# A change to a kernel

A Trainium2 kernel in raw Bass. Each change is traced through the code before it is run; then its result is given, and at the end why.

## The inputs

From the reference program:

~~~python
D_MODEL = 2048
BATCH = 1
SEQ = 256
DEPTH = 1
GRID_W = 64
CTX_LEN = 256
EPS = 1e-6
POOL_GROUPS = 4
POOL_WINDOWS = (2, 4, 8, 16)
POOL_W = D_MODEL // 2
POOL_GC = POOL_W // POOL_GROUPS
POOL_OUT = D_MODEL // POOL_GROUPS
FOUR_GROUPS = 4
FOUR_W = D_MODEL // 2
FOUR_GC = FOUR_W // FOUR_GROUPS
D_SSD = D_MODEL
HEAD_DIM = 64
SSD_HEADS = D_SSD // HEAD_DIM
SSD_GROUPS = 4
HEADS_PER_GROUP = SSD_HEADS // SSD_GROUPS
D_STATE = 128
CONV_W = 5
CHUNK = 128
D_FF = ((8 * D_MODEL // 3 + 255) // 256) * 256
XBC = D_SSD + 2 * SSD_GROUPS * D_STATE
SSD_IN = XBC + 2 * SSD_HEADS
Z_OFF = SSD_IN
POOL_OFF = Z_OFF + D_SSD
FOUR_OFF = POOL_OFF + POOL_W
GATE_OFF = FOUR_OFF + FOUR_W
N_IN = GATE_OFF + 3 * D_MODEL
HG_HEADS = 8
HG_DK = 128
HG_DV = 128
HG_WIDTH = HG_HEADS * HG_DV
HG_CHUNK = 32
ATT_HEADS = 8
ATT_KV_HEADS = 2
HEAD_DIM_2 = 128
ATT_WIDTH = ATT_HEADS * HEAD_DIM_2
WINDOW = 128
ATT_BLOCK = 128
ROPE_THETA = 10000.0
D_MIX = HG_WIDTH + ATT_WIDTH
N_MOD = 6
def setup_inputs(seed=0):
    out = dict(first_inputs(seed))
    for name, value in second_inputs(seed + 1).items():
        if name != "x":
            out[name + "_2"] = value
    return out
def setup_inputs(seed=0):
    import zlib
    import numpy as np
    out = dict(_drawn_inputs(seed))
    spreads = {}
    factors = {'ctx': 5.317,
     'c_ctx': 5.081,
     'b_ada': 4.435,
     'norm_mix_w': 3.353,
     'norm_ffn_w': 3.632,
     'conv_b': 24.079,
     'd_skip': 200.0,
     'ssd_norm_w': 6.153,
     'pool_scale': 6.631,
     'ctx_2': 4.243,
     'b_mod_2': 5.572,
     'norm_mix_g_2': 6.013,
     'norm_ffn_g_2': 3.948,
     'hg_norm_g_2': 7.739,
     'q_norm_g_2': 8.0,
     'k_norm_g_2': 8.0,
     'attn_sink_2': 8.0}
    for name, (base, spread) in spreads.items():
        noise = np.random.default_rng([zlib.crc32(name.encode()), seed]).standard_normal(out[name].shape)
        drawn = base * np.exp(spread * noise) if base else spread * noise
        out[name] = __import__('jax').numpy.asarray(drawn.astype(out[name].dtype))
    for name, factor in factors.items():
        out[name] = (out[name] * factor).astype(out[name].dtype)
    return out
~~~

## The kernel

This version passes the check below. Parts that the changes do not touch are left out, as marked.

~~~python
from contextlib import ExitStack
import concourse.bass as bass
from concourse import mybir
ALU = mybir.AluOpType
ACT = mybir.ActivationFunctionType
AX = mybir.AxisListType
F32 = mybir.dt.float32
F32R = mybir.dt.float32r
P = 128
D = 2048
KT = D // P
T = 256
FF = 5632
FT = FF // P
HF = FT // 2
# ... lines 16 to 21 stand in the diff
WAYS = 4
SMALL = {}
def _small(name, n):
    SMALL[name] = (sum(w for _, w in SMALL.values()), n)
for _n, _w in [("b_ada", 96), ("norm_mix_w", 16), ("norm_ffn_w", 16), ("conv_w", 120), ("conv_b", 24),
               ("d_skip", 32), ("ssd_norm_w", 16), ("pool_scale", 16), ("final_norm_w", 16), ("c", 16),
               ("c_ctx", 16), ("b_mod_2", 96), ("norm_mix_g_2", 16),
               ("norm_ffn_g_2", 16), ("hg_lb_2", 32), ("hg_norm_g_2", 1), ("q_norm_g_2", 1),
               ("k_norm_g_2", 1), ("attn_sink_2", 8), ("a_log", 1), ("dt_bias", 1)]:
    _small(_n, _w)
NSMALL = sum(w for _, w in SMALL.values())
QT = KT // 4
FIRST = ("dt", 0), ("conv", 16), ("conv", 17), ("conv", 18), ("conv", 19), ("conv", 0)
FIRST_BANK = 7, 0, 1, 2, 5, 6
NST = 8
EARLY = 1, 1, 1, 2, 2, 2, 2, 5
WIDTH = {"w_first": len(FIRST) * QT * P, "w_in_s": 2048, "w_in_t": 2048, "w_pool": 1024, "w_fourier": 1024, "w_ssd_out": 2048,
         "w_out": 2048, "w_ffn_gu": 2048, "w_ffn_down": 2816, "w_in2_i": 2048, "w_in2_s": 2048, "w_in2_v": 2048,
         "w_out_2": 1024, "w_gu_2": 2048, "w_down_2": 2816}
class Tile:
    def __init__(self, kind, idx, n, total, ring, bank=None):
        self.kind, self.idx, self.n, self.total, self.ring, self.last, self.bank = kind, idx, n, total, ring, None, bank
CONDS = {(0, 2): 2, (0, 5): 2, (1, 0): 2, (1, 2): 1, (1, 5): 2}
def mod_stage(layer, j):
    return (layer, j) if (layer, j) in CONDS else (layer, 2 if j > 1 else 0)
class Plan:
    def __init__(self):
        self.beats, self.pieces, self.tiles = [], [], {}
        self.jobs, self.posts, self.turns = [], [], False
        self.pace, self.flow = [2.0, 5.0], [0.0, 0.0]
        self.back, self.modded, self.cond = iter(()), set(), {}
        self.lins, self.aux = "lin3", "aux_b"
# ... lines 54 to 72 left out
        while (layer, j) not in self.modded:
# ... lines 74 to 118 left out
def mods(s, layer, js):
# ... lines 120 to 126 left out
    for j, half in order:
# ... lines 128 to 140 left out
        for m in range(KT):
# ... lines 142 to 154 left out
def startup(s):
    tiles = []
    for (kind, idx), bank in zip(FIRST, FIRST_BANK):
        s.tiles[kind, idx] = Tile(kind, idx, 512, KT, None, bank)
# ... lines 159 to 201 left out
def schedule():
# ... lines 203 to 284 left out
    def ffn(layer, gu, down, before, late):
# ... lines 286 to 314 left out
    ffn(0, "w_ffn_gu", "w_ffn_down", before0, late0)
# ... lines 316 to 403 left out
    for m in range(16):
        s.lin("res", ("out2b", m), [("w_out_2", m, 1)], T)
# ... lines 406 to 410 left out
    ffn(1, "w_gu_2", "w_down_2", before1, lambda: None)
# ... lines 412 to 416 left out
    def up(self, name, *key, n=1):
        self.count[name] = self.count.get(name, 0) + n
        self.table[(name, *key)] = self.count[name]
        self.last[self.engine] = name, self.count[name]
        return self.sems[name], n
    def at(self, name, *key):
        if name == "fence":
            return [x for n, v in self.table[("fence", *key)].values() for x in (self.sems[n], v)] if not self.dry else []
        if self.dry:
            return self.sems[name], 0
        return self.sems[name], self.table[(name, *key)]
    def fence(self, i):
        self.table.setdefault(("fence", i), {})[self.engine] = self.last[self.engine]
class Blank:
# ... lines 431 to 434 left out
    rearrange = bitcast = unsqueeze = to_broadcast = _none
class Buf:
    def __init__(self, t, sem=None, after=None):
        self.t, self.sem, self.holder, self.after = t, sem, None, after
class Slots:
    def __init__(self, marks):
        self.where, self.before, self.left, self.marks = {}, {}, {}, marks
    def claim(self, buf, *key):
        if key not in self.where:
            self.where[key], self.before[key] = buf, buf.holder
            buf.holder = key
        return self.where[key].t
    def take(self, ring, *key):
        if key not in self.where:
            ring.append(ring.pop(0))
            self.claim(ring[-1], *key)
        return self.where[key].t
    def buf(self, *key):
        return Blank() if self.marks.dry and key not in self.where else self.where[key].t
    def sem(self, *key):
        return "raw0" if self.marks.dry and key not in self.where else self.where[key].sem
    def free(self, *key, by):
        self.left[key] = by if isinstance(by, list) else [by]
    def freed(self, *key):
        held = self.before[key]
        marks = self.left.get(held) if held else ([self.where[key].after] if self.where[key].after else [])
        if self.marks.dry:
            return []
        return [x for m in marks for x in self.marks.at(*m)]
# ... lines 464 to 466 left out
    def wait_ge(self, *pairs):
        for sem, value in zip(pairs[::2], pairs[1::2]):
            if value > self.seen.get(id(sem), 0):
                self.e.wait_ge(sem, value)
                self.seen[id(sem)] = value
# ... lines 472 to 482 left out
            made = on[beat[0]](*beat[1:])
            if made is None:
                continue
            live[beat] = made
        next(live[beat], None)
def build(nc, A, out):
    ctx = ExitStack()
    with ctx:
        program(nc, A, out, ctx)
SEMS = ("small_in cst_in x_in ctx_in raw0 raw1 raw2 raw3 st0 st1 st2 st3 st4 st5 st6 st7 w0 w1 poolm_in dft1_in dft2_in xres_in "
        "rc_in rs_in cond0 cond1 am_in stored zero hi lo used pool_mm ada_pe ada_sum rms_pe tr_pe dt_pe ssd_pe pf_pe hg_pe at_pe "
        "sum_p sum_v init_v ada_v mod_v start_v conv_v dt_v ssd_v pf_v merge_v res_v norm_v ffn_v hg_v at_v mat_v "
        "cond_a silu_a start_a sq_a conv_a tok_a dt_a ssd_a z_a pf_a gate_a norm_a ffn_a val_a hg_a at_a").split()
def program(nc, A, out, ctx):
    def sb(name, n, dt=F32, stack=ctx):
        return stack.enter_context(nc.sbuf_tensor(name, [P, n], dt))
    M = Marks()
    for name in SEMS:
        M.sems[name] = ctx.enter_context(nc.semaphore(f"s_{name}"))
    up, at = M.up, M.at
    S = Slots(M)
    raw_t = [sb(f"raw{i}", PIECE)[:, :] for i in range(NRAW)]
    raws = [Buf(t, f"raw{i}") for i, t in enumerate(raw_t)]
    splits = [Buf((sb(f"whi{i}", PIECE, F32R)[:, :], sb(f"wlo{i}", PIECE, F32R)[:, :])) for i in range(NSPLIT)]
    small = sb("small", NSMALL)
    cst = sb("cst", 5 * P)
    ident, ones, triF, triB, rotm = (cst[:, i * P:(i + 1) * P] for i in range(5))
    modv = sb("modv", 2 * 8 * 16)
    mv = modv[:, :].rearrange("p (l j k) -> p l j k", l=2, j=8)
    hT = [sb(f"hT{i}", 16 * 512, F32R)[:, :].rearrange("p (k n) -> p k n", k=16) for i in range(2)]
    res = sb("res", 16 * T)
    xR = res[:, :].rearrange("p (k n) -> p k n", k=16)
# ... lines 515 to 520 stand in the diff
    sel = misc[:, 144:148].rearrange("p (v w) -> p v w", v=2)
    lbv = misc[:, 168:200]
    lb, oml = lbv[:, 0:16], lbv[:, 16:32]
    scopes, names = [], [0]
    def scope():
        scopes.append(ctx.enter_context(ExitStack()))
    def leave():
        scopes.pop().close()
    def carve(n, dt=F32):
        names[0] += 1
        return sb(f"t{names[0]}", n, dt, scopes[-1])[:, :]
    def carve3(k, n, dt=F32):
        return carve(k * n, dt).rearrange("p (k n) -> p k n", k=k)
    def pair(k, n):
        return [carve3(k, n, F32R) for _ in range(2)]
    def ring(n, make, after=None):
        return [Buf(make(), None, after) for _ in range(n)]
    banks = [Buf(ctx.enter_context(nc.psum_tensor(f"ps{i}", [P, 512], F32))[:, :]) for i in range(8)]
    rings = {"lin3": banks[0:3], "lin4": banks[0:4], "aux_b": banks[3:5], "aux_c": banks[4:8], "aux_2": banks[4:6], "aux_1": banks[4:5]}
    scope()
    sqs0 = ring(2, lambda: carve(PIECE))
    rstd0 = carve(512)
    cin = carve3(16, T)
    accm = [[carve(512) for _ in range(2)] for _ in range(2)]
    rows = [carve(512) for _ in range(2)]
    start_ring = [Buf(carve(PIECE), f"st{i}") for i in range(NST)]
    leave()
    f0 = ("fence", 0)
    scope()
    region = carve(2048)
    scope()
    BT, CT, Btok = carve3(4, T), carve3(4, T), carve3(4, 512)
# ... lines 553 to 591 left out
    def ffn_memory(after):
        return {"hid": pair(HF, T), "rs": carve(T), "av": carve(16), "tp": ring(4, lambda: carve(T), after),
                "sq": ring(3, lambda: carve(T), after)}
    scope()
    F = [ffn_memory(f3), None]
    mod_memory((0, 5), f3, 2)
    mod_rings[1, 0], cond_rings[1, 0] = mod_rings[0, 5], cond_rings[0, 5]
    c2sq = ring(1, lambda: carve(PIECE), ("mod_v", 0, 1, 0, 1, KT - 1))
    c2tmp = [Buf(c2sq[0].t[:, i * T:(i + 1) * T], None, ("norm_a", "c2")) for i in range(2)]
# ... lines 601 to 639 left out
    F[1] = ffn_memory(f7)
# ... lines 641 to 643 left out
    ffn_tmp = [[Buf(b.t, None, after) for b in F[i]["tp"]] for i, after in ((0, f3), (1, f7))]
    for i in range(2):
        for n, b in enumerate(F[i]["tp"]):
            b.after = ("norm_v", f"ffn{i}", 12 + n)
    n2_tmp = [Buf(b.t, None, f4) for b in F[0]["tp"]]
    sq_rings = {"out": gt[0:3], "down01": F[0]["sq"], "n2": F[0]["sq"], "out2b": [Buf(b.t, None, ("fence", 8)) for b in rawq]}
    sums = {"out": Buf(sum_out, None, f2), "out2b": Buf(way_sc[0][:, 0, 0:T], None, ("fence", 8))}
    for n, name in enumerate(("down01", "n2")):
        sums[name] = Buf(F[0]["tp"][n].t, None, ("ffn_v", "hid", 0, FT - 1))
# ... lines 653 to 659 left out
    def bc(ap, n=64):
        return ap.unsqueeze(2).to_broadcast([P, ap.shape[1], n])
# ... lines 662 to 671 left out
    def sp(e):
# ... lines 673 to 675 left out
        e.dma_start(cst[:, :], A["consts"]).then_inc(*up("cst_in", n=16))
# ... lines 677 to 696 left out
    def pool(e):
        g = Seen(e)
        M.engine = "pool"
        def mod(layer, j, half, m, first, cond):
            b = S.take(mod_rings[mod_stage(layer, j)], "mod", layer, j, half, m)
            S.free("mod", layer, j, half, m, by=("mod_v", len(cond) - 1, layer, j, half, m))
# ... lines 703 to 705 left out
            for v, n in enumerate(cond):
                S.free("cond", layer, v, half, n, by=("mod_v", v, layer, j, half, m))
# ... lines 708 to 717 left out
            e.dma_start(xR, A["xT"]).then_inc(*up("xres_in", n=16))
        def ctx2(_):
            loads = [divmod(n, 4) for n in range(8)]
            for n in range(13):
                for r, i in (loads.pop(0) for _ in range({0: 2, 2: 1, 4: 1, 6: 1, 8: 1, 10: 1, 11: 1}.get(n, 0))):
                    b = S.take(mod_rings[0, 5], "c2", r, i)
                    S.free("c2", r, i, by=("norm_v", "c2h", 4 * i + 3) if r else ("sq_a", "c2", i))
                    g.wait_ge(*S.freed("c2", r, i))
                    e.dma_start(b, A["ctxT_2"][:, i * PIECE:(i + 1) * PIECE]).then_inc(*up(S.sem("c2", r, i), "c2", r, i, n=16))
                if n in (1, 3, 5, 7):
                    i = n // 2
                    sq = S.buf("sq", "c2", i)
                    g.wait_ge(*at("sq_a", "c2", i))
                    e.tensor_tensor(sq[:, 0:512], sq[:, 0:512], sq[:, 512:PIECE], ALU.add).then_inc(*up("sum_p", "c2", 2, i))
                    g.wait_ge(*at("sum_p", "c2", 2, i))
                    e.tensor_tensor(sq[:, 0:T], sq[:, 0:T], sq[:, T:512], ALU.add).then_inc(*up("sum_p", "c2", i))
                yield
        def hg_in():
            g.wait_ge(*at(*f5))
            for d in range(2):
                e.memset(cumc[d][:, T - d * T:T - d * T + 1], 0.0)
                e.memset(cuml[d][:, d * T:d * T + 1], 0.0)
            for d in range(2):
                ins = e.memset(KE[d], 0.0)
            ins.then_inc(*up("zero"))
        run(beats, {"mod": mod, "cond": cond, "pf_load": pf_load, "ctx2": ctx2, "hg_in": hg_in})
    def pe(e):
        g = Seen(e)
        M.engine = "pe"
        def mm(o, l, r, start=True, stop=True):
            return e.matmul(o, l, r, start=start, stop=stop)
# ... lines 749 to 754 stand in the diff
                S.free("rms", name, by=("norm_v", "var") if name == "n2" else ("norm_a", name))
                g.wait_ge(*S.freed("rms", name), *at("cst_in"), *at("sum_v", name, ADDED))
                mm(ps, ones, S.buf("sq", name, 0), True, False).then_inc(*up("rms_pe", name, 0))
# ... lines 758 to 763 stand in the diff
            bank, b = banks[3 + c % 2], S.buf("ada", c, k)
            S.claim(bank, "adaps", c)
            S.free("adaps", c, by=("mod_v", "mv_first", c))
            first = k == min(i for i in range(8) if on_pe(c, i))
            g.wait_ge(*S.freed("adaps", c), *at("init_v", "c2"), *at(S.sem("ada", c, k), "ada", c, k))
            for i in range(2):
                ins = mm(bank.t[0:2, :], c2[:, 2 * k + i, :], b[:, i * 512:(i + 1) * 512], first and i == 0, False)
            ins.then_inc(*up("ada_pe", c, k))
        def ada_sum(c):
            ps, k = banks[3 + c % 2].t, max(i for i in range(8) if not on_pe(c, i))
            g.wait_ge(*at("init_v", "sel"))
            for v in range(2):
                g.wait_ge(*at("ada_v", c, k, v))
                ins = mm(ps[0:2, :], sel[:, v, :], accm[c % 2][v], False, v == 1)
            ins.then_inc(*up("ada_sum", c))
        def ada_tr(c):
            ps = banks[3 + c % 2].t
            g.wait_ge(*at("start_a", "row", c), *at("cst_in"))
            turn(lambda i: ps[:, 2 * i:2 * i + 2], lambda i: rows[c % 2][0:2, i * P:(i + 1) * P], 4, ident[0:2, 0:2]).then_inc(*up("ada_pe", "tr", c))
        def rms_in(v):
            for i in range(KT):
                if i == 0:
                    S.claim(banks[6 + v], "rms", f"in{v}")
                    S.free("rms", f"in{v}", by=("norm_a", f"in{v}"))
                    g.wait_ge(*S.freed("rms", f"in{v}"), *at("cst_in"))
                g.wait_ge(*at("sq_a", f"in{v}", i // 4))
                sq = S.buf("sq", f"in{v}", i // 4)
                ins = mm(S.buf("rms", f"in{v}")[:, 0:T], ones, sq[:, i % 4 * T:(i % 4 + 1) * T], i == 0, i == KT - 1)
                if i % 4 == 3:
                    ins.then_inc(*up("rms_pe", f"in{v}", i // 4))
                    S.free("sq", f"in{v}", i // 4, by=("rms_pe", f"in{v}", i // 4))
# ... lines 795 to 801 left out
        def of_res(stage):
            if stage == "out":
                return hcols(LAT)
            if stage[:4] == "out2":
                return (lambda k: (hT[0][:, 8 + k, CTX], hT[1][:, 8 + k, CTX])) if stage == "out2b" else hcols(CTX)
            hid = F[int(stage[4])]["hid"]
            return lambda k: (hid[0][:, k, :], hid[1][:, k, :])
        def inputs(t, k):
            if t.bank is not None:
# ... lines 811 to 815 left out
            if t.kind == "gate_f" and t.idx[1] == 0:
                return at("norm_v", f"ffn{t.idx[0]}", k)
            if t.kind in ("hq", "aq", "fg"):
                return at("norm_v", "n2h", k if t.kind == "fg" else 15)
            if t.kind == "val":
                return at("norm_v", "n2h", k) if t.idx[1] + t.idx[2] > 2 else at("norm_v", "c2h", 15)
            if t.kind == "res" and t.idx[1] == 0:
# ... lines 823 to 827 left out
                if stage == "out2b":
# ... lines 829 to 831 left out
        def product(t, p, a, b, g0, last):
# ... lines 833 to 836 left out
            if g0 == 0 and (a == 0 or t.bank is not None):
                if t.bank is None:
                    S.take(rings[t.ring], "ps", t)
                else:
                    S.claim(banks[t.bank], "ps", t)
# ... lines 842 to 888 left out
        def turn(ps, src, n, idn=ident):
# ... lines 890 to 902 left out
        def dt():
# ... lines 904 to 909 left out
            for i, z in enumerate((z1, z2)):
                ins = turn(lambda q: ps[:, (i * 4 + q) * 64:(i * 4 + q + 1) * 64], lambda q: z[:, q * P:(q + 1) * P], 4, ident[0:64, 0:64])
# ... lines 912 to 921 left out
            mm(ps2[:, 0:256], ones, dak).then_inc(*up("dt_pe", "sum"))
# ... lines 923 to 929 left out
        def ssd(gr):
# ... lines 931 to 942 left out
            def diag(h):
                w = S.buf("W", gr, h)
                for q in range(2):
                    if h == 0:
                        S.claim(pd[q], "diag", gr, q)
# ... lines 948 to 974 left out
            for h in range(8):
                S.claim(pb, "decay", gr, h)
                g.wait_ge(*S.freed("decay", gr, h), *at("dt_v", "acsT"), *at("init_v", "identR"))
                for d in range(2):
                    rs, o = d * 32 + 8 * gr + h, pb.t[:, d * T:(d + 1) * T]
                    mm(o, pick[:, rs:rs + 1].to_broadcast([P, P]), acsT, True, False)
                    ins = mm(o.rearrange("p (q l) -> p q l", q=2), masks[d], identR.unsqueeze(1).to_broadcast([P, 2, P]), False, True)
# ... lines 982 to 999 left out
            for c in range(4):
                g.wait_ge(*at("sq_a", "ssd", gr, c))
                mm(S.buf("rmsg", gr)[:, 0:T], ones, ysb[:, 1, (c % 2) * T:(c % 2 + 1) * T], c == 0, c == 3).then_inc(*up("rms_pe", "ssd", gr, c))
# ... lines 1003 to 1032 left out
        def ev_res(t):
            stage, m = t.idx
            if stage in ("out", "down01", "out2b"):
# ... lines 1036 to 1039 left out
        def ctx2(_):
            for i in range(4):
                yield
                yield
                if i == 0:
                    S.claim(banks[6], "rms", "c2")
                    S.free("rms", "c2", by=("norm_a", "c2"))
                    g.wait_ge(*S.freed("rms", "c2"), *at("cst_in"))
                g.wait_ge(*at("sum_p", "c2", i))
                mm(S.buf("rms", "c2")[:, 0:T], ones, S.buf("sq", "c2", i)[:, 0:T], i == 0, i == 3).then_inc(*up("rms_pe", "c2", i))
                S.free("sq", "c2", i, by=("rms_pe", "c2", i))
# ... lines 1051 to 1054 left out
        def hgrn(h):
# ... lines 1056 to 1094 left out
            g.wait_ge(*S.freed("hsq", h), *at("hg_a", "sq", h))
            mm(S.buf("hsq", h)[:, 0:T], ones, sqh).then_inc(*up("hg_pe", "hsq", h))
        def head_sum(key, w, n):
            S.take(rings["aux_c"], "hn", *key)
            g.wait_ge(*S.freed("hn", *key), *at("at_a", "sq", *key))
            mm(S.buf("hn", *key)[:, 0:n], ones, way_sc[w][:, 0, 0:n]).then_inc(*up("at_pe", "hn", *key))
# ... lines 1101 to 1141 left out
    def act(e):
        g = Seen(e)
        M.engine = "act"
        fn = e.activation
        def square(ring, name, i, x, n, scale=1.0):
            if i == 0 and name in sums:
                S.claim(sums[name], "sq", name, i)
            else:
                S.take(ring, "sq", name, i)
            g.wait_ge(*S.freed("sq", name, i))
            fn(S.buf("sq", name, i)[:, 0:n], x, ACT.Square, scale=scale).then_inc(*up("sq_a", name, i))
        def root(name, o, n, width, end=15):
            g.wait_ge(*at("rms_pe", name, end), *at("init_v", "eps"))
            fn(o, S.buf("rms", name)[:, 0:n], ACT.Sqrt, scale=1.0 / width, bias=e_eps).then_inc(*up("norm_a", name))
# ... lines 1156 to 1164 left out
        def rms_in(v):
            x, rs, _ = streams[v]
            g.wait_ge(*at("x_in" if v else "ctx_in"))
            for i in range(4):
                S.take(sqs0, "sq", f"in{v}", i)
                g.wait_ge(*S.freed("sq", f"in{v}", i))
                sq = S.buf("sq", f"in{v}", i).rearrange("p (k n) -> p k n", k=4)
                fn(sq, x[:, 4 * i:4 * i + 4, :], ACT.Square).then_inc(*up("sq_a", f"in{v}", i))
            g.wait_ge(*at("rms_pe", f"in{v}", 3), *at("init_v", "eps"))
            fn(rs, S.buf("rms", f"in{v}")[:, 0:T], ACT.Sqrt, scale=1.0 / D, bias=e_eps).then_inc(*up("norm_a", f"in{v}"))
# ... lines 1175 to 1177 left out
        def ada_h(c):
            for v, (x, _, cols) in enumerate(streams):
                g.wait_ge(*at("start_v", "n", v), *at("start_v", "a", c, 1 - v))
                for k in range(2 * c, 2 * c + 2):
                    fn(x[:, k, :], x[:, k, :], ACT.Identity, scale=avec[:, 1 - v, k:k + 1], bias=mv[:, 0, 6 - 6 * v, k:k + 1]).then_inc(
# ... lines 1183 to 1193 left out
        def silu(m):
# ... lines 1195 to 1197 left out
            fn(CT[:, m - 20:m - 19, :] if m >= 20 else c, c, ACT.Silu, bias=sm("conv_b", m, 1)).then_inc(*up("conv_a", m))
# ... lines 1199 to 1217 left out
        def dt():
# ... lines 1219 to 1222 left out
            fn(z2, z2, ACT.Exp, scale=-1.0).then_inc(*up("dt_a", "exp"))
# ... lines 1224 to 1236 left out
        def ssd(gr):
# ... lines 1238 to 1244 left out
            for h in range(8):
# ... lines 1246 to 1249 left out
                for d in range(2):
                    for q in range(2):
                        c, rs = slice(d * T + q * P, d * T + (q + 1) * P), d * 32 + 8 * gr + h
                        ins = fn(ex[:, c], pb[:, c], ACT.Exp, bias=dtk[:, 2 + q, rs:rs + 1])
# ... lines 1254 to 1258 left out
            for c in range(4):
                m = 4 * gr + c
                g.wait_ge(*at("ssd_v", "y2", m), *(at("rms_pe", "ssd", gr, c - 2) if c > 1 else at("ssd_pe", "yT", gr, 1)))
                fn(ysb[:, 1, (c % 2) * T:(c % 2 + 1) * T], y2[:, m, :], ACT.Square).then_inc(*up("sq_a", "ssd", gr, c))
            yield
            g.wait_ge(*at("rms_pe", "ssd", gr, 3), *at("init_v", "eps"))
            fn(ysb[:, 0, 0:T], S.buf("rmsg", gr)[:, 0:T], ACT.Sqrt, scale=1.0 / 512, bias=e_eps).then_inc(*up("norm_a", "ssd", gr))
            S.free("rmsg", gr, by=("norm_a", "ssd", gr))
# ... lines 1267 to 1278 left out
            for i in range(2):
                g.wait_ge(*done(t), *(at("tr_pe", "conv", 15) if t.idx < 2 else at(*f1)))
                fn(dst[:, i, (t.idx % 2) * 512:(t.idx % 2 + 1) * 512], S.buf("ps", t, i), ACT.Copy).then_inc(*up("pf_a", "pv_", t.idx, i))
                S.free("ps", t, i, by=("pf_a", "pv_", t.idx, i))
            M.table["pf_a", "pv", t.idx] = M.table["pf_a", "pv_", t.idx, 1]
        def pool_fourier():
            for c in range(8):
                g.wait_ge(*at("pf_pe", "dT", c), *at(*f1))
                fn(dT[0][:, c, :], S.buf("dTp", c)[:, 0:T], ACT.Copy).then_inc(*up("pf_a", "dT", c))
            def channels(gr):
                S.take(abs_, "ab", gr)
                S.free("ab", gr, by=("pf_pe", "fT", 2 * gr + 1))
                for i in range(2):
                    c = 2 * gr + i
                    g.wait_ge(*at("pf_pe", "ch", c), *S.freed("ab", gr))
                    fn(S.buf("ab", gr)[:, i, :], S.buf("ch", c), ACT.Copy).then_inc(*up("pf_a", "ab", c))
                    S.free("ch", c, by=("pf_a", "ab", c))
            channels(0)
            for gr in range(4):
                if gr < 3:
                    channels(gr + 1)
                for i in (2 * gr, 2 * gr + 1):
                    g.wait_ge(*at("pf_pe", "fT", i))
                    fn(fT[0][:, i, :], S.buf("fTp", i)[:, 0:T], ACT.Copy).then_inc(*up("pf_a", "fT", i))
        def ev_gate(t):
            i, m = t.idx
            S.take(gt, "g", i, m)
            S.free("g", i, m, by=("merge_v", i, m))
            g.wait_ge(*done(t), *S.freed("g", i, m))
            fn(S.buf("g", i, m), S.buf("ps", t)[:, 0:T], ACT.Sigmoid).then_inc(*up("gate_a", i, m))
            S.free("ps", t, by=("gate_a", i, m))
# ... lines 1310 to 1322 stand in the diff
        def ev_gate_f(t):
            layer, m = t.idx
            S.take(F[layer]["tp"], "gf", layer, m)
            S.free("gf", layer, m, by=("ffn_v", "hid", layer, m))
            g.wait_ge(*done(t), *S.freed("gf", layer, m))
            fn(S.buf("gf", layer, m), S.buf("ps", t)[:, 0:T], ACT.Silu).then_inc(*up("ffn_a", "g", layer, m))
            S.free("ps", t, by=("ffn_a", "g", layer, m))
        def ev_up_f(t):
            layer, m = t.idx
            i = m % HF
            g.wait_ge(*at("ffn_v", "mul", layer, m), *(done_of("res", (f"down{layer}0", 15)) if m == HF else ()))
            fn(F[layer]["hid"][0][:, i, :], S.buf("gf", layer, m), ACT.Copy).then_inc(*up("ffn_a", "hid", layer, m))
        def ctx2(_):
            yield
            for i in range(4):
                g.wait_ge(*at(S.sem("c2", 0, i), "c2", 0, i))
                square(c2sq, "c2", i, S.buf("c2", 0, i), PIECE)
                yield
                yield
            for i in range(4):
                if i == 0:
                    root("c2", c2rs, T, D, 3)
                for k in range(4 * i, 4 * i + 4):
                    g.wait_ge(*at("norm_v", "xc2", k))
                    fn(hT[0][:, k, CTX], S.buf("tc2", k), ACT.Identity, bias=mv[:, 1, 6, k:k + 1]).then_inc(*up("norm_a", "c2h", k))
                yield
        def norm2(_):
            g.wait_ge(*at(*f4))
            root("down01", rs2, T, D)
            yield
            g.wait_ge(*at("norm_v", "var"))
            fn(rs3, rs3, ACT.Sqrt).then_inc(*up("norm_a", "n2"))
            yield
            for i in range(4):
                for k in range(4 * i, 4 * i + 4):
                    g.wait_ge(*at("norm_v", "xn2", k))
                    fn(hT[0][:, k, LAT], S.buf("tn2", k), ACT.Identity, bias=mv[:, 1, 0, k:k + 1]).then_inc(*up("norm_a", "n2h", k))
# ... lines 1360 to 1379 left out
        def hg_gates(h):
            for d in range(2):
                g.wait_ge(*at("hg_v", "kk", h, d))
                fn(S.buf("f", h, d), S.buf("f", h, d), ACT.Ln).then_inc(*up("hg_a", "ln", h, d))
                fn(kk[d][:, T:512], kk[d][:, T:512], ACT.Ln, scale=-1.0).then_inc(*up("hg_a", "lk", h, d))
# ... lines 1385 to 1398 left out
        def hgrn(h):
# ... lines 1400 to 1406 left out
            def keys_of(d):
                c0, lk = cuml[d], kk[d][:, T:512]
                g.wait_ge(*at("hg_v", "lk", h, d), *at("zero"), *(at("hg_pe", "sc", h - 1, 1) if h else ()))
                for j in range(8):
# ... lines 1411 to 1414 left out
                    fn(KE[d][:, j, n], lk[:, n], ACT.Exp, bias=bi).then_inc(*up("hg_a", "KE", h, d, j))
# ... lines 1416 to 1434 left out
            fn(sqh, S.buf("o", h)[:, 0:T], ACT.Square).then_inc(*up("hg_a", "sq", h))
            yield
            g.wait_ge(*at("hg_pe", "hsq", h), *at("init_v", "eps"))
            fn(rsh, S.buf("hsq", h)[:, 0:T], ACT.Sqrt, scale=1.0 / P, bias=e_eps).then_inc(*up("hg_a", "rs", h))
            S.free("hsq", h, by=("hg_a", "rs", h))
# ... lines 1440 to 1466 left out
        def head(key, w, src, came, n):
            S.claim(ways[w], "way", *key)
            S.free("way", *key, by=("at_v", "rope", *key) if key[0] == "k" else ("at_v", "cat", 8 + key[1]))
            g.wait_ge(*came, *S.freed("way", *key))
            fn(way_sc[w][:, 0, 0:n], src, ACT.Square).then_inc(*up("at_a", "sq", *key))
            yield
            g.wait_ge(*at("at_pe", "hn", *key), *at("init_v", "eps"))
            fn(way_sc[w][:, 1, 0:n], S.buf("hn", *key)[:, 0:n], ACT.Sqrt, scale=1.0 / P, bias=e_eps).then_inc(*up("at_a", "rs", *key))
            S.free("hn", *key, by=("at_a", "rs", *key))
# ... lines 1476 to 1479 left out
        def attend(h):
# ... lines 1481 to 1483 left out
            yield
            yield
            yield
            snk = sm("attn_sink_2", h, 1)
            for i in range(2):
                b, o = 8 * i, way_st[w]
                sc = way_sc[w][:, i, :]
                g.wait_ge(*at("at_v", "max", h, i))
                fn(sc, sc, ACT.Exp, bias=o[:, b + 1:b + 2], accum_out=o[:, b + 2:b + 3]).then_inc(*up("at_a", "p", h, i))
                fn(o[:, b + 3:b + 4], snk, ACT.Exp, bias=o[:, b + 1:b + 2]).then_inc(*up("at_a", "sink", h, i))
            yield
            yield
            yield
            for i in range(2):
                g.wait_ge(*at("at_pe", "pT", h, i))
                fn(way_pT[w][:, :, i * P:(i + 1) * P], S.buf("pT", h, i).rearrange("p (c n) -> p c n", c=4), ACT.Copy).then_inc(*up("at_a", "pT", h, i))
                S.free("pT", h, i, by=("at_a", "pT", h, i))
            yield
            g.wait_ge(*at("at_v", "o", h), *done_of("vtok", 0))
            fn(hT[0][:, 8 + h, CTX], way_sc[w][:, 0, 0:T], ACT.Copy).then_inc(*up("at_a", "cat", 8 + h))
        run(beats, {"cond_silu": cond_silu, "rms_in": rms_in, "ada_sum": ada_sum, "ada_h": ada_h, "stage": stage, "silu": silu, "btok": btok, "xtok": xtok, "ev_dt": ev_dt, "dt": dt, "ssd": ssd, "ev_z": ev_z,
                    "ev_tok": ev_tok, "pool_fourier": pool_fourier, "ev_gate": ev_gate, "ev_res": ev_res, "ffn_in": ffn_in,
                    "ev_gate_f": ev_gate_f, "ev_up_f": ev_up_f, "ctx2": ctx2, "norm2": norm2, "ev_val": ev_val, "hg_lb": hg_lb,
                    "ev_fg": ev_fg, "hg_gates": hg_gates, "ev_hq": ev_hq, "ev_hgg": ev_hgg, "hgrn": hgrn, "ev_kraw": ev_kraw,
                    "ev_vtok": ev_vtok, "at_in": at_in, "ev_aq": ev_aq, "keys": keys, "attend": attend, "end": M.fence})
    def dve(e):
        g = Seen(e)
        M.engine = "dve"
        tt, ts = e.tensor_tensor, e.tensor_scalar
        def stt(o, a, s, b, op0, op1):
            return e.scalar_tensor_tensor(out=o, in0=a, scalar=s, in1=b, op0=op0, op1=op1)
# ... lines 1515 to 1520 stand in the diff
        e.memset(sel[:, 0, 0:1], 1.0).then_inc(*up("init_v", "sel1"))
        e.memset(sel[:, 1, 1:2], 1.0).then_inc(*up("init_v", "sel"))
        g.wait_ge(*at("silu_a", 1))
        e.tensor_copy(c2[:, :, 0], csil[:, 0, :]).then_inc(*up("init_v", "c20"))
        e.tensor_copy(c2[:, :, 1], csil[:, 1, :]).then_inc(*up("init_v", "c2"))
        def ada(c, k):
            if on_pe(c, k):
                return
            b, ks = S.buf("ada", c, k), [i for i in range(k + 1) if not on_pe(c, i)]
            g.wait_ge(*at(S.sem("ada", c, k), "ada", c, k))
            for i in range(2):
                for v in range(2):
                    o, cv = accm[c % 2][v], csil[:, v, 2 * k + i:2 * k + i + 1]
                    w = b[:, i * 512:(i + 1) * 512]
                    if len(ks) == 1 and i == 0:
                        g.wait_ge(*(at("ada_sum", c - 2) if c > 1 else ()))
                        ins = ts(o, w, cv, None, ALU.mult)
                    else:
                        g.wait_ge(*(at("ada_v", c, k, v, 0) if i else at("ada_v", c, ks[-2], v)))
                        ins = stt(o, w, cv, o, ALU.mult, ALU.add)
                    ins.then_inc(*(up("ada_v", c, k, v) if i else up("ada_v", c, k, v, 0)))
        def norm_in(v):
            x, rs, _ = streams[v]
            g.wait_ge(*at("norm_a", f"in{v}"))
            e.reciprocal(rs, rs).then_inc(*up("start_v", "rs", v))
            g.wait_ge(*at("start_v", "rs", v))
            tt(x, x, rs.unsqueeze(1).to_broadcast([P, KT, T]), ALU.mult).then_inc(*up("start_v", "n", v))
        def ada_tr(c):
            pv = banks[3 + c % 2].t[:, 0:8].rearrange("p (j k v) -> p j k v", j=2, k=2)
            ks = slice(2 * c, 2 * c + 2)
            g.wait_ge(*at("ada_pe", "tr", c), *at("small_in"))
            for j in (1, 0):
                for v in range(2):
                    ins = tt(mv[:, 0, j + 6 * v, ks], pv[:, 1 - j, :, v], sm("b_ada", j * 16 + 2 * c, 2), ALU.add)
                ins.then_inc(*up("mod_v", "mv_scale" if j else "mv_first", c))
            g.wait_ge(*at("mod_v", "mv_scale", c))
            for v in range(2):
                stt(avec[:, v, ks], mv[:, 0, 1 + 6 * v, ks], 1.0, sm("norm_mix_w", 2 * c, 2), ALU.add, ALU.mult).then_inc(
# ... lines 1559 to 1564 left out
        def begin():
# ... lines 1566 to 1568 left out
            tt(pick, ident[:, 0:64], ident[:, 64:P], ALU.add)
            e.tensor_copy(identR, ident).then_inc(*up("init_v", "identR"))
# ... lines 1571 to 1576 left out
        def mod(layer, j, half, m, first, cond):
            b, bias = S.buf("mod", layer, j, half, m), "b_mod_2" if layer else "b_ada"
            g.wait_ge(*at("small_in"), *at(S.sem("mod", layer, j, half, m), layer, j, half, m))
            for v, n in enumerate(cond):
                o = mv[:, layer, j + 6 * v, m:m + 1]
                g.wait_ge(*at("cond_a", layer, v, half, n))
                if v < len(cond) - 1:
                    g.wait_ge(*(at("mod_v", 0, *unread) if unread else at(*f3)))
                    unread[:] = layer, j, half, m
                if not first:
                    g.wait_ge(*at("mod_v", v, layer, j, 1 - half, m))
                e.tensor_tensor_reduce(c2sq[0].t if v < len(cond) - 1 else b, b, S.buf("cond", layer, v, half, n), 1.0,
                                       sm(bias, j * 16 + m, 1) if first else o, ALU.mult, ALU.add, o).then_inc(*up("mod_v", v, layer, j, half, m))
                if not first and m == KT - 1:
                    M.table["mod_v", "mv", layer, j + 6 * v] = M.table["mod_v", v, layer, j, half, m]
        def ev_dt(t):
            S.claim(Es[2], "z", 5)
            S.free("z", 5, by=("dt_pe", "acsT"))
            for i, b in enumerate((Es[0], Es[1], xws[0], xws[1], xws[2])):
                S.claim(b, "z", i)
# ... lines 1597 to 1679 left out
        def ssd(gr):
# ... lines 1681 to 1783 left out
            g.wait_ge(*at("norm_a", "ssd", gr))
# ... lines 1785 to 1824 left out
        RES = {"out": (0, 2, None), "down00": (0, 5, "out"), "down01": (0, 5, "down00"), "out2a": (1, 2, None), "out2b": (1, 2, "out2a"),
               "down10": (1, 5, "out2b"), "down11": (1, 5, "down10")}
        def ev_res(t):
            stage, m = t.idx
            layer, j, before = RES[stage]
            g.wait_ge(*done(t), *at("mod_v", "mv", layer, j))
            if stage == "out":
                g.wait_ge(*at("xres_in"))
            elif stage == "out2a":
                g.wait_ge(*at("norm_v", "x3", m))
            elif before:
                g.wait_ge(*at("res_v", before, m))
            stt(xR[:, m, :], S.buf("ps", t)[:, 0:T], mv[:, layer, j, m:m + 1], xR[:, m, :], ALU.mult, ALU.add).then_inc(*up("res_v", stage, m))
            S.free("ps", t, by=("res_v", stage, m))
            for name in {"out": ("out",), "down01": ("down01", "n2"), "out2b": ("out2b",)}.get(stage, ()):
                i = m - 1
                if 0 < i <= ADDED:
                    total = S.buf("sq", name, 0)
                    g.wait_ge(*at("sq_a", name, i), *(at("sum_v", name, i - 1) if i > 1 else at("sq_a", name, 0)))
                    tt(total, total, S.buf("sq", name, i), ALU.add).then_inc(*up("sum_v", name, i))
                    S.free("sq", name, i, by=("sum_v", name, i))
        def modulate(ks, c, tag, tmps, tkey, src, came, a, rs, layer, sh, last):
            lag = min(len(tmps) - 1, 2)
            for k in range(ks[0], ks[-1] + 1 + lag):
                if k in ks:
                    S.claim(tmps[k % len(tmps)], tkey, k)
                    S.free(tkey, k, by=("norm_v", last, k))
                    g.wait_ge(*S.freed(tkey, k), *came(k))
                    stt(S.buf(tkey, k), src(k), a[:, k:k + 1], rs, ALU.mult, ALU.mult).then_inc(*up("norm_v", tag, k))
                if k - lag in ks:
                    i = k - lag
                    g.wait_ge(*at("norm_a", last, i))
                    stt(hT[1][:, i, c], S.buf(tkey, i), mv[:, layer, sh, i:i + 1], hT[0][:, i, c].bitcast(F32), ALU.add,
                        ALU.subtract).then_inc(*up("norm_v", last, i))
        def inverse(o, name):
            g.wait_ge(*at("norm_a", name))
# ... lines 1861 to 1872 stand in the diff
            g.wait_ge(*done(t), *at("ffn_a", "g", layer, m))
            tt(b, S.buf("ps", t)[:, 0:T], b, ALU.mult).then_inc(*up("ffn_v", "mul", layer, m))
            S.free("ps", t, by=("ffn_v", "mul", layer, m))
            g.wait_ge(*at("ffn_a", "hid", layer, m))
            tt(F[layer]["hid"][1][:, i, :], b, F[layer]["hid"][0][:, i, :].bitcast(F32), ALU.subtract).then_inc(*up("ffn_v", "hid", layer, m))
        def ctx2(_):
            for _ in range(9):
                yield
            inverse(c2rs, "c2")
            scaled(avec[:, 1, :], 7, 1, "norm_mix_g_2").then_inc(*up("norm_v", "a", "c2"))
            g.wait_ge(*at("norm_v", "a", "c2"), *at("mod_v", "mv", 1, 6))
            def quarter(k):
                return S.buf("c2", 1, k // 4).rearrange("p (k n) -> p k n", k=4)[:, k % 4, :]
            def came(k):
                return at(S.sem("c2", 1, k // 4), "c2", 1, k // 4)
            for i in range(4):
                modulate(range(4 * i, 4 * i + 4), CTX, "xc2", c2tmp, "tc2", quarter, came, avec[:, 1, :], c2rs, 1, 6, "c2h")
                yield
        def norm2(_):
            yield
            g.wait_ge(*at("norm_a", "down01"))
            stt(rs3, rs2, EPS, rs2, ALU.mult, ALU.mult).then_inc(*up("norm_v", "var0"))
            g.wait_ge(*at("norm_v", "var0"), *at("rms_pe", "n2", 15))
            stt(rs3, S.buf("rms", "n2")[:, 0:T], 1.0 / D, rs3, ALU.mult, ALU.add).then_inc(*up("norm_v", "var"))
            a = avec[:, 0, :]
            scaled(a, 1, 1, "norm_mix_g_2").then_inc(*up("norm_v", "a0", "n2"))
            g.wait_ge(*at("norm_v", "a0", "n2"))
            tt(a, a, sm("final_norm_w"), ALU.mult).then_inc(*up("norm_v", "a", "n2"))
            yield
            inverse(rs3, "n2")
            g.wait_ge(*at("norm_v", "a", "n2"), *at("mod_v", "mv", 1, 0), *at("norm_v", "rs", "n2"))
# ... lines 1904 to 1906 left out
        def x3(i):
            if i == 0:
                inverse(rs2, "down01")
            g.wait_ge(*at("norm_v", "rs", "down01"))
            for k in range(2 * i, 2 * i + 2):
                stt(xR[:, k, :], xR[:, k, :], sm("final_norm_w", k, 1), rs2, ALU.mult, ALU.mult).then_inc(*up("norm_v", "x3", k))
# ... lines 1913 to 1929 left out
        one_t = ones[:, 0:1].to_broadcast([P, T])
# ... lines 1931 to 1957 left out
        def hgrn(h):
# ... lines 1959 to 1962 left out
            def keys_of(d):
# ... lines 1964 to 1970 left out
                tt(Ql[d][:, 0:2, :].rearrange("p a (j c) -> p a j c", j=4), qv(c0[:, o:o + T]),
                   st.rearrange("p (a j) -> p a j", a=2).unsqueeze(3).to_broadcast([P, 2, 4, 32]), ALU.subtract)
# ... lines 1973 to 2006 left out
            g.wait_ge(*at("hg_a", "rs", h))
            e.reciprocal(rsh, rsh).then_inc(*up("hg_v", "rs", h))
            g.wait_ge(*at("hg_v", "rs", h))
# ... lines 2010 to 2017 left out
        def head(key, w, src, gname, dst, n):
            rs4 = way_sc[w][:, 1, 0:n]
            g.wait_ge(*at("at_a", "rs", *key))
            e.reciprocal(rs4, rs4).then_inc(*up("at_v", "rs", *key))
            g.wait_ge(*at("at_v", "rs", *key))
# ... lines 2023 to 2137 left out
def layout(v):
# ... lines 2139 to 2141 left out
    tile = lambda a: np.ascontiguousarray(a[0].T.reshape(KT, P, T).transpose(1, 0, 2)).reshape(P, KT * T)
# ... lines 2143 to 2165 left out
    dt_w = blocks(np.concatenate([w[:, 3072:3136], np.zeros((D, 64), np.float32)], 1))[0]
# ... lines 2167 to 2169 left out
    by_rows = lambda w: w.reshape(2, PIECE, -1, KT, P).transpose(2, 0, 3, 4, 1)
    o["w_ada_r"], o["w_mod_2"] = by_rows(v["w_ada"][0][:, 2 * D:]), by_rows(v["w_mod_2"][0])
# ... lines 2172 to 2188 left out
def kernel(**inputs):
# ... lines 2190 to 2195 left out
    out = nc.dram_tensor("out_x", (P, KT * T), F32, kind="ExternalOutput").ap()
# ... lines 2197 to 2199 left out
    return np.ascontiguousarray(y.reshape(P, KT, T).transpose(2, 1, 0)).reshape(1, T, D)
~~~

## The check

Each version is built for the chip and then run in the instruction-level simulator with its race detector on. The run must end, and the outputs must be finite and agree with the reference within bounds. A version can fail by a data race, a semaphore race, a deadlock, NaN or inf, wrong values, a read of memory that it has not written, or a refusal by the build. The simulator fills memory that was never written with NaN and refuses most reads of bytes that still belong to an earlier tile.

## Change 1, to the kernel above

~~~diff
--- before.py
+++ after.py
@@ -16,6 +16,7 @@
 EPS = 1e-6
 PIECE = 1024
 AHEAD = 2
+BY_TOKEN = "out", "out2b"
 ADDED = 11
 NRAW, NSPLIT = 4, 3
 NEG = -1e30
@@ -515,6 +516,7 @@
     misc = sb("misc", 200)
     e_eps = misc[:, 0:1]
     av64 = misc[0:64, 1:2]
+    rs_col = misc[:, 4:6]
     csil = misc[:, 16:48].rearrange("p (v k) -> p v k", v=2)
     c2 = misc[:, 80:112].rearrange("p (k v) -> p k v", v=2)
     avec = misc[:, 112:144].rearrange("p (v k) -> p v k", v=2)
@@ -749,6 +751,8 @@
         def rms_sum(bank, name, i):
             if i <= ADDED:
                 return
+            if name in BY_TOKEN:
+                return rms_tokens(bank, name, i)
             ps = bank.t[:, 0:T]
             if i == ADDED + 1:
                 S.claim(bank, "rms", name)
@@ -758,6 +762,24 @@
             g.wait_ge(*at("sq_a", name, i))
             mm(ps, ones, S.buf("sq", name, i), False, i == 15).then_inc(*up("rms_pe", name, i))
             S.free("sq", name, i, by=("rms_pe", name, i))
+        def rms_tokens(bank, name, i):
+            if i == ADDED + 1:
+                S.claim(bank, "rms", name)
+                S.free("rms", name, by=("norm_v", f"ffn{int(name == 'out2b')}", KT - 1))
+                g.wait_ge(*S.freed("rms", name), *at("cst_in"), *at("sum_v", name, ADDED))
+            for n in (0, i) if i == ADDED + 1 else (i,):
+                g.wait_ge(*at("sq_a", name, n))
+                for q in range(2):
+                    ins = mm(bank.t[:, T + q:T + q + 1], S.buf("sq", name, n)[:, q * P:(q + 1) * P], ones[:, 0:1], n + q == 0, n == 15 and q == 1)
+                ins.then_inc(*up("rms_pe", name, n))
+                if n:
+                    S.free("sq", name, n, by=("rms_pe", name, n))
+            if i < 15:
+                return
+            g.wait_ge(*at("norm_v", "rs", name))
+            for q in range(2):
+                ins = mm(bank.t[:, q * P:(q + 1) * P], rs_col[:, q:q + 1].to_broadcast([P, P]), ident)
+            ins.then_inc(*up("rms_pe", "spread", name))
         def ada(c, k):
             if not on_pe(c, k):
                 return
@@ -1310,13 +1332,17 @@
         def ev_res(t):
             stage, m = t.idx
             if stage in ("out", "down01", "out2b"):
+                if m == 14:
+                    fn(rs_col, rs_col, ACT.Sqrt)
                 g.wait_ge(*at("res_v", stage, m))
                 square(sq_rings[stage], stage, m, xR[:, m, :], T)
                 if stage == "down01":
                     square(sq_rings["n2"], "n2", m, xR[:, m, :], T, sm("final_norm_w", m, 1))
         def ffn_in(layer):
             g.wait_ge(*at(*(f7 if layer else f3)))
-            root("out2b" if layer else "out", F[layer]["rs"], T, D)
+            name = "out2b" if layer else "out"
+            g.wait_ge(*at("rms_pe", name, 15), *at("init_v", "eps"))
+            fn(rs_col, S.buf("rms", name)[:, T:T + 2], ACT.Sqrt, scale=1.0 / D, bias=e_eps).then_inc(*up("norm_a", name))
             for k in range(KT):
                 g.wait_ge(*at("norm_v", f"x{layer}", k))
                 fn(hT[0][:, k, LAT], S.buf(f"tm{layer}", k), ACT.Identity, bias=mv[:, layer, 3, k:k + 1]).then_inc(*up("norm_a", f"ffn{layer}", k))
@@ -1515,6 +1541,7 @@
         def scaled(o, sc, layer, norm, after=()):
             g.wait_ge(*at("mod_v", "mv", layer, sc), *at("small_in"))
             return stt(o, mv[:, layer, sc, :], 1.0, sm(norm), ALU.add, ALU.mult)
+        e.memset(rs_col, 1.0)
         e.memset(e_eps, EPS).then_inc(*up("init_v", "eps"))
         e.memset(sel, 0.0).then_inc(*up("init_v", "sel0"))
         g.wait_ge(*at("init_v", "sel0"))
@@ -1861,12 +1888,12 @@
             e.reciprocal(o, o).then_inc(*up("norm_v", "rs", name))
         def ffn_in(layer):
             f, name = F[layer], "out2b" if layer else "out"
-            inverse(f["rs"], name)
+            inverse(rs_col, name)
             g.wait_ge(*at(*f3) if layer == 0 else at(*f7))
             scaled(f["av"], 4, layer, "norm_ffn_g_2" if layer else "norm_ffn_w").then_inc(*up("norm_v", "a", layer))
-            g.wait_ge(*at("norm_v", "a", layer), *at("mod_v", "mv", layer, 3))
+            g.wait_ge(*at("norm_v", "a", layer), *at("mod_v", "mv", layer, 3), *at("rms_pe", "spread", name))
             modulate(range(KT), LAT, f"x{layer}", ffn_tmp[layer], f"tm{layer}", lambda k: xR[:, k, :], lambda k: at("res_v", name, k),
-                     f["av"], f["rs"], layer, 3, f"ffn{layer}")
+                     f["av"], S.buf("rms", name)[:, 0:T], layer, 3, f"ffn{layer}")
         def ev_up_f(t):
             layer, m = t.idx
             i, b = m % HF, S.buf("gf", layer, m)
~~~

### Trace

1. The diff, hunk by hunk.
- `BY_TOKEN` names the stages "out" and "out2b".
- `rs_col = misc[:, 4:6]` is two fp32 columns.
- `rms_sum` sends those stages to the new `rms_tokens`, which uses `bank.t` columns 256, 257 and 0..255, semaphore `rms_pe`, and a new wait on `norm_v`.
- ACT `ev_res` gains an unmarked Sqrt on `rs_col` at m = 14.
- ACT `ffn_in` writes `rs_col` instead of `F[layer]["rs"]`.
- DVE gains `e.memset(rs_col, 1.0)`.
- DVE `ffn_in` inverts `rs_col`, waits for "spread", and reads PSUM as `rs`.

2. Does `misc[:, 4:6]` overlap another view? The views are 0:1, 1:2 (64 partitions), 16:48, 80:112, 112:144, 144:148 and 168:200. Columns 4 and 5 belong to none of them. The memory is already allocated, so space does not grow.

3. Who fills `rs_col` before the first Sqrt? `e.memset(rs_col, 1.0)` has no increment, but the next DVE instruction is `e.memset(e_eps, EPS).then_inc(*up("init_v", "eps"))`. ACT waits for that in `rms_in`, long before stage "out". The Trainium skill's PSUM page calls the VectorE queue strict FIFO, so the later increment follows the earlier memset. The value there is 1, and sqrt(1) = 1.

4. The m = 14 Sqrt also runs for "down01". Could it overwrite `rs_col` while PE's spread still reads it? DVE waits for `rms_pe` "spread" before `modulate`, ACT waits for `norm_v` "x0" in `ffn_in`, and "down01" comes later. It reads 1/rms, which is positive. At "out2b", m = 14, it reads ACT's own earlier write; many waits on other engines that in turn depended on later ACT marks lie between. At "out" the warm-up write and the `ffn_in` write are separated by `rms_pe` 15, which depends on `sq_a` 15, a later ACT instruction. No fault here.

5. The sums. At i = 12, n runs over 0 and 12.
- n = 0, q = 0: stationary `sq[:, 0:128]`, moving `ones[:, 0:1]`, output [128, 1] at column 256, start True.
- n = 0, q = 1: n + q = 1, start False, column 257. The start at column 256 cleared the bits of the whole bank in all quadrants, so column 257 is overwritten, not added to stale data.
- n = 12 adds to both columns, and so do 13 and 14. At i = 15, q = 1, stop is True.

Slot 0 already holds squares 0..11 because of `at("sum_v", name, ADDED)`. Column 256 never has its own stop, but the PSUM page says the last flag has no observable effect on hardware. Each output row is a token, so columns 256 and 257 hold the sums for tokens 0..127 and 128..255. The mathematics agrees.

6. The spread: stationary `rs_col[:, q:q+1].to_broadcast([P, P])`, moving `ident`. The output [m, n] is the sum over k of rs[k]·ident[k, n] = rs[n], at columns q·128 + n. Values are right, and a broadcast stationary of this form is already used with `pick`. PE writes the bank after `norm_v` "rs", which follows `norm_a`, so ACT's read of the bank has ended. The DVE `stt` has one PSUM tensor input and `xR` in SBUF, which is legal.

7. The release of the bank moves from `norm_a` to `norm_v` "ffn…", KT − 1. A later claimant waits for DVE's modulation, whose needs are the spread and ACT's Identity writes. No cycle comes from that alone.

8. The new wait on PE is `g.wait_ge(*at("norm_v", "rs", name))`, inside the i = 15 call. PE's queue stops there until DVE's `inverse`. The chain is: PE spread needs `norm_v` "rs"; DVE `inverse` needs `norm_a`; ACT issues `norm_a` in `ffn_in` after `g.wait_ge(*at(*(f7 if layer else f3)))`. What does that fence contain? `M.fence` stores `self.last[self.engine]` for each engine that runs it at "end", and `at` returns the pairs of all of them, PE included. `up` sets `last`, so after the i = 15 call PE's last mark is `("rms_pe", "spread", name)` and no longer `("rms_pe", name, 15)`.

9. Is the fence recorded on PE before or after that call? PE has its own `ev_res(t)` for stages "out", "down01" and "out2b"; lines 1036 to 1039 and the place of fence 3 in `schedule` are left out. The printed memory gives evidence. `sq_rings["out"]` is `gt[0:3]`, and "out2b" uses `rawq` and `way_sc` after fence 8. `F[0]` and `F[1]` are made with `after` f3 and f7, and ACT waited f3 or f7 just before `root` wrote `F[layer]["rs"]`, so the fence protects memory that the earlier phase still uses. The squares of "out" appear to be in that phase's buffers, and PE reads them up to i = 15. A fence guarding their reuse would have to follow the i = 15 sum in PE's order.

10. Under that order, for layer 0: PE issues the sums for 12..15, increments `rms_pe` for 15 and waits for `norm_v` "rs". ACT finishes square 15, reaches `ffn_in` and waits for fence 3, whose PE part is the spread's value of `rms_pe`. That value is one above the count for 15. DVE waits in `inverse(rs_col, name)` for `norm_a`. PE waits for DVE, DVE for ACT, ACT for PE. Formerly PE's mark at the fence was sum 15, which needed only ACT's squares, so no cycle existed. Nothing in the new lines takes the spread out of the fence, and ACT's fence wait was kept although `F[layer]["rs"]` is no longer written.

11. Could the fence be earlier? If it is recorded before the call, the cycle vanishes, and steps 2 to 7 find nothing else. Other ACT beats between `ev_res` 15 and `ffn_in` that need later PE work would also stall against the blocked PE; these are left out too.

12. Weighing. Arithmetic, bank flags, operand rules and accesses to `rs_col` hold. The riskiest addition is PE's wait for a value that ACT produces only behind a fence likely to include PE's own later mark. The placement is inferred from buffer reuse rather than printed, so doubt remains. The forecast is a deadlock at the first `ffn_in`.

Verdict before the run: it deadlocks (chance of passing: 32 in 100).

### Result

The version deadlocked.

~~~text
DeadlockException: Deadlock detected!
simulate(): machine quiescent with 26 timeline(s) still parked — deadlock:
  core 0 I-10158: parked on SemWait { wait: SyncWait { sync_type: semaphore, id: 154, ant_name: Some("s_norm_v"), wait_mode: sem_ge_imm, wait_value: Some(1), wait_reg: None }, receive_overhead_ns: 29 }
  core 0 I-30562: parked on SemWait { wait: SyncWait { sync_type: semaphore, id: 170, ant_name: Some("s_norm_a"), wait_mode: sem_ge_imm, wait_value: Some(7), wait_reg: None }, receive_overhead_ns: 7 }
  core 0 I-36089: parked on SemWait { wait: SyncWait { sync_type: semaphore, id: 135, ant_name: Some("s_rms_pe"), wait_mode: sem_ge_imm, wait_value: Some(30), wait_reg: None }, receive_overhead_ns: 8 }
[cut]
~~~

## Trying a fix

Step 10's cycle: PE's spread wait is `s_norm_v` at 1, DVE's `inverse` is `s_norm_a` at 7, and `s_rms_pe` at 30 is 8 + 16 + 5 + the spread, likely a fence wait. The message is cut. The fence must keep sum 15, count 29.

~~~diff
--- before.py
+++ after.py
@@ -777,8 +777,10 @@
             if i < 15:
                 return
+            summed = M.last[M.engine]
             g.wait_ge(*at("norm_v", "rs", name))
             for q in range(2):
                 ins = mm(bank.t[:, q * P:(q + 1) * P], rs_col[:, q:q + 1].to_broadcast([P, P]), ident)
             ins.then_inc(*up("rms_pe", "spread", name))
+            M.last[M.engine] = summed
         def ada(c, k):
             if not on_pe(c, k):
~~~

The fence then names sum 15, already issued before PE stops, for every waiting engine and in both layers. The spread touches only `rs_col`, `ident` and the bank, which `norm_v` guards, so the fenced memory loses nothing. No space or count changes. The remaining risk is a left-out beat before `ffn_in` that needs PE work behind the spread, or a fault the deadlock hid; a pass is likelier than not. Chance of passing: 80 in 100.

The patched version passed the check.

The run confirms that leaving the spread's mark out of the fences breaks the ring; the patched version was not run on a chip. The patch cures the fault: sum 15 stays in the fence, and `rs_col` and the bank keep their own `norm_a`, `norm_v` and `rms_pe` waits. What it gives up is the fence's cover of the spread's reads and write. Layer 1 shares these lines; its part was not tested alone, and that its fence too would name sum 15 rests on left-out lines, since the place where `f7` is recorded is not printed.

## Why change 1 failed

The rule is the code's: `up` sets `last` and `fence` stores it for each engine that records the fence, so a fence recorded after the spread includes an increment that needs ACT's later `norm_a`. At the first `ffn_in` such a fence is `f3`, and ACT makes that mark only behind it. Before the change, sum 15 needed ACT's squares and DVE's sums of them, but no later `norm_a`. By the Trainium skill's page on debugging hangs, unsatisfiable semaphore waits hang the chip too; that was not run.

The trace in hindsight. The forecast was right, and by the real cause. Steps 8 to 10 decided it. Step 10 is wrong in one detail, that sum 15 "needed only ACT's squares": it needed DVE's sums too, which closes no cycle. Step 9 inferred the fence's place from buffer reuse, because the lines of `schedule` that record it are left out; the value 30 that the message prints for `s_rms_pe`, together with the pass of a patch that changes only which PE mark the fences record, settles that doubt for the first `ffn_in`. DVE's own wait for the spread cannot be the one printed, because it stands behind the parked `inverse`. The failing run stopped there and could not settle steps 2 to 7 in full; the patched version keeps the lines that they judge and passed.

To carry over. When an engine gains a late increment that waits on other engines, check every fence that records that engine's last mark: an engine that must supply the wait's input has to do so before it waits on a fence that includes that increment or a later one of the same engine.
